# A change to a kernel

A Trainium2 kernel in raw Bass for eight cores. Each change is traced through the code before it is run; then its result is given, and at the end why.

## The inputs

From the reference program:

~~~python
D_MODEL = 1024
BATCH = 16
SEQ = 2048
DEPTH = 2
MEM_LEN = 256
N_MIXERS = 2
N_RET_LAYERS = (DEPTH + 1) // 2
N_CONV_LAYERS = DEPTH // 2
MIX_WIDTH = 2 * D_MODEL
XATTN_HEADS = 4
XATTN_WIDTH = MIX_WIDTH // 4
XATTN_HEAD_DIM = XATTN_WIDTH // XATTN_HEADS
BRANCH_WIDTH = MIX_WIDTH - XATTN_WIDTH
RET_HEADS = 8
RET_QK_DIM = D_MODEL // RET_HEADS
RET_V_DIM = BRANCH_WIDTH // RET_HEADS
CHUNK = 128
CONV_WIDTH = 31
ROPE_BASE = 10000.0
EPS = 1e-6
RET_IN_WIDTH = 2 * D_MODEL + BRANCH_WIDTH + XATTN_WIDTH + MIX_WIDTH
CONV_IN_WIDTH = 2 * BRANCH_WIDTH + XATTN_WIDTH + MIX_WIDTH
def setup_inputs(seed: int = 0) -> dict:
    key = jax.random.key(seed)
    ks = jax.random.split(key, 20)
    f32 = jnp.float32
    nrm = lambda k, shape, scale: jax.random.normal(k, shape, f32) * scale
    x = jax.random.normal(ks[0], (BATCH, SEQ, D_MODEL), f32)
    mem = jax.random.normal(ks[1], (BATCH, MEM_LEN, D_MODEL), f32)
    offset = jax.random.randint(ks[2], (BATCH, 1), 0, 1024, dtype=jnp.int32)
    positions = offset + jnp.arange(SEQ, dtype=jnp.int32)[None, :]
    return {
        "x": x,
        "mem": mem,
        "positions": positions,
        "mem_norm_g": 1.0 + nrm(ks[3], (D_MODEL,), 0.02),
        "w_mem_kv": nrm(ks[4], (D_MODEL, 2 * XATTN_WIDTH), D_MODEL ** -0.5),
        "norm_pre_g": 1.0 + nrm(ks[5], (DEPTH, D_MODEL), 0.02),
        "norm_post_g": 1.0 + nrm(ks[6], (DEPTH, D_MODEL), 0.02),
        "ret_w_in": nrm(ks[7], (N_RET_LAYERS, D_MODEL, RET_IN_WIDTH), D_MODEL ** -0.5),
        "ret_w_out": nrm(ks[8], (N_RET_LAYERS, MIX_WIDTH, D_MODEL), MIX_WIDTH ** -0.5),
        "conv_w_in": nrm(ks[9], (N_CONV_LAYERS, D_MODEL, CONV_IN_WIDTH), D_MODEL ** -0.5),
        "conv_dw_w": nrm(ks[10], (N_CONV_LAYERS, CONV_WIDTH, BRANCH_WIDTH), CONV_WIDTH ** -0.5),
        "conv_dw_b": nrm(ks[11], (N_CONV_LAYERS, BRANCH_WIDTH), 0.02),
        "conv_ln_g": 1.0 + nrm(ks[12], (N_CONV_LAYERS, BRANCH_WIDTH), 0.02),
        "conv_ln_b": nrm(ks[13], (N_CONV_LAYERS, BRANCH_WIDTH), 0.02),
        "conv_w_out": nrm(ks[14], (N_CONV_LAYERS, MIX_WIDTH, D_MODEL), MIX_WIDTH ** -0.5),
    }
~~~

## The kernel

This version passes the check below. Parts that the changes do not touch are left out, as marked.

~~~python
import math
import numpy as np
from contextlib import ExitStack
import concourse.bass as bass
import concourse.mybir as mybir
from concourse.bass_utils import run_bass_kernel_spmd
F32 = mybir.dt.float32
BF16 = mybir.dt.bfloat16
I32 = mybir.dt.int32
AF = mybir.ActivationFunctionType
ALU = mybir.AluOpType
AX = mybir.AxisListType
D = 1024
MEM = 256
EPS = 1e-6
NH = 8
DV = 192
BW = 1536
CW = 31
NCH = 4
T = NCH * 128
RET_IN = 6144
CONV_IN = 5632
KB = 1024
RW = T + 28
MAGIC = 12582912.0
TWO_PI = 2.0 * math.pi
L0_ORDER = list(range(12))
L1_ORDER = [0, 3, 1, 4, 2, 5, 6, 7, 8, 9, 10]
# ... lines 30 to 37 left out
    def up(self, name, key):
        self.total[name] = self.total.get(name, 0) + 1
        self.now[name, key] = self.total[name]
    def at(self, name, key):
        return 1 if self.known is None else self.known[name, key]
    def full(self, key):
        return (0, 1) if self.known is None else self.known_banks[key][:2]
    def empty(self, key):
        return (0, 1) if self.known is None else self.known_banks[key][2:]
# ... lines 47 to 59 left out
    mask = causal[:, None, :] * (g ** -128.0)[None, :, None]
    c["c_mask"] = mask.astype(np.float32)
    xi = g[:, None] ** (idx[None, :] + 1.0)
    c["c_xi"] = np.ascontiguousarray(np.broadcast_to(xi[None], (128, NH, 128))).astype(np.float32)
    zs = (g[None, :] ** (127.0 - idx[:, None])) * (128.0 ** -0.5)
# ... lines 65 to 74 left out
def emit(nc, N, nseq, seqlen):
    ngs = seqlen // T
    ng = nseq * ngs
    ntok = nseq * seqlen
    ncht = ntok // 128
    consts, cdec = make_consts()
    def din(name, shape, dt=F32):
        return nc.dram_tensor(name, list(shape), dt, kind="ExternalInput").ap()
    x_d = din("x", [ntok, D])
    mem_d = din("mem", [nseq * MEM, D])
    pos_d = din("pos", [128, ncht], I32)
    wkv_d = din("w_mem_kv", [D, D])
    w_in_d = [din("ret_w_in", [D, RET_IN]), din("conv_w_in", [D, CONV_IN])]
    w_out_d = [din("ret_w_out", [2048, D]), din("conv_w_out", [2048, D])]
    gmem_d = din("g_mem", [128, 8])
    gpre_d = din("g_pre", [128, 2, 8])
    gpost_d = din("g_post", [128, 2, D])
    dw_d = din("dw_w", [128, 12 * 32])
    dwb_d = din("dw_b", [128, 12])
    lng_d = din("ln_g", [128, 12])
    lnb_d = din("ln_b", [128, 12])
    cd = {k: din(k, v.shape) for k, v in consts.items()}
    out_d = nc.dram_tensor("out", [ntok, D], F32, kind="ExternalOutput").ap()
    wkv_s = nc.dram_tensor("wkv_s", [2, 128, 8, 512], BF16).ap()
    win_s = [nc.dram_tensor("win0_s", [12, 128, 8, 512], BF16).ap(),
# ... lines 100 to 106 stand in the diff
        def sem(name):
            return st.enter_context(nc.semaphore(name))
        X = sb("X", [128, NCH, D], F32)
        hb = [sb(f"hb{i}", [128, D], BF16) for i in range(2)]
        junk = sb("junk", [128, D], BF16)
        hT = sb("hT", [128, 8, T], BF16)
# ... lines 113 to 115 left out
        def a16(off, n):
            return arena[:, off // 2: off // 2 + n]
        def a32(off, n):
            return arena32[:, off // 4: off // 4 + n]
# ... lines 120 to 135 left out
        RSTD = a32(32 * KB, T)
        NMR = a32(34 * KB, T)
        VAR = a32(36 * KB, T)
# ... lines 139 to 151 stand in the diff
        gluT = sb("gluT", [128, 12, T + 32], BF16)
        ident = sb("ident", [128, 128], BF16)
        ones = sb("ones", [128, 128], BF16)
        invf = sb("invf", [128, 64], F32)
        mask = sb("mask", [128, NH, 128], F32)
        xi = sb("xi", [128, NH, 128], F32)
        zs = sb("zs", [128, NH], F32)
        gmem = sb("gmem", [128, 8], F32)
        gpre = sb("gpre", [128, 2, 8], F32)
        gpost = sb("gpost", [128, 2, D], F32)
        WD = sb("WD", [128, 12, 8, 4, 32], BF16)
        dwb = sb("dwb", [128, 12], F32)
        lng = sb("lng", [128, 12], F32)
        lnb = sb("lnb", [128, 12], F32)
        mhalf = sb("mhalf", [128, 4], F32)
# ... lines 167 to 173 stand in the diff
        psum = st.enter_context(nc.psum_tensor("psum", [128, 8, 512], F32))
        psum16 = psum.bitcast(BF16)
        def bank(i):
            return psum[:, i, :]
        def bank16(i):
            return psum16[:, i, :]
        def o_part(ob, n):
            return bank(ob + n // 2)[:, (n % 2) * DV:(n % 2) * DV + DV]
        def cell(i, n):
            return small[:, 4 * i:4 * i + n]
        n_ss = [cell(0 + i, 4) for i in range(2)]
        n_rs = [cell(2 + i, 4) for i in range(2)]
        m_ss = [cell(4 + i, 1) for i in range(2)]
        m_rs = [cell(6 + i, 1) for i in range(2)]
# ... lines 188 to 195 stand in the diff
        s_cast = {}
        for b in range(2):
            s_cast["kv", b] = sem(f"wkv_cast{b}")
        for L, order in ((0, L0_ORDER), (1, L1_ORDER)):
            for b in order:
                s_cast["in", L, b] = sem(f"win{L}_cast{b}")
            for b in range(2):
                s_cast["out", L, b] = sem(f"wout{L}_cast{b}")
        s_ws = [sem(f"ws_in{i}") for i in range(3)]
# ... lines 205 to 212 stand in the diff
        s_sq = sem("square_sum")
        s_ms = sem("mean_square")
        s_rstd = sem("rstd")
        s_hb = sem("normed_row")
        s_qk = sem("rotated_tile")
        s_stbf = sem("state_bf")
# ... lines 219 to 227 stand in the diff
        s_lst = sem("ln_sum")
        s_ln = sem("ln_stat")
        s_std = sem("ln_std")
# ... lines 231 to 256 left out
        def full(key):
            b, n = N.full(key)
            return s_full[b], n
# ... lines 260 to 266 stand in the diff
            def tensor_program(t):
# ... lines 268 to 270 left out
                def fill(key, b, pair=False):
                    banks = (b, b + 1) if pair else (b,)
                    for i in {owed[x] for x in banks if x in owed}:
                        t.wait_ge(s_free[i[0]], i[1])
                    freed[b] += 1
                    for x in banks:
                        owed[x] = (b, freed[b])
                    filled[banks[-1]] += 1
                    N.banks[key] = (banks[-1], filled[banks[-1]], b, freed[b])
                def mm(out, pairs):
                    ins = None
                    for i, (l, r) in enumerate(pairs):
                        ins = t.matmul(out, lhsT=l, rhs=r, start=(i == 0), stop=(i == len(pairs) - 1))
                    return ins
                def transposes(b, src, n):
                    ins = None
                    for k in range(n):
                        ins = t.transpose(out=bank16(b)[:, k * 128:(k + 1) * 128],
                                          in_=src[:, k * 128:(k + 1) * 128], identity=ident[:])
                    return ins
# ... lines 291 to 379 left out
                def tail(g, c):
                    t.wait_ge(*empty(("o", g, c, 0)))
                    t.wait_ge(*empty(("o", g, c, 1)))
                    for p in range(2):
# ... lines 384 to 406 stand in the diff
                        for nb in range(2):
                            ins = mm(bank(b0 + nb), [(yT[:, m, c * 128:(c + 1) * 128], Wo[nb][:, m, :])
# ... lines 409 to 425 left out
                def up_and_gate(g, cb):
                    i, s = cb // 4, cb % 4
                    for kind, wk, b in (("u", ("in1", g, i), 2 * (cb % 2)), ("g", ("in1", g, 3 + i), 2 * (cb % 2) + 1)):
                        if s == 0:
                            t.wait_ge(*w_in(wk))
                        fill((kind, g, cb), b)
                        mm(bank(b), [(WS[w_slot(wk)][:, k, s * 128:(s + 1) * 128], hT[:, k, :]) for k in range(8)]
# ... lines 433 to 439 stand in the diff
                    for q in range(8):
                        for c in range(4):
                            ins = t.matmul(bank(b)[32 * c:32 * c + 32, :], lhsT=WD[:, cb, q, c, :],
                                           rhs=R[cb % 2][:, c, 4 * q:4 * q + T], start=(q == 0), stop=(q == 7))
                    ins.then_inc(s_full[b], 1)
                def ln_sums(g, cb):
                    if cb == 0:
                        fill(("lm", g), 6)
                        fill(("lq", g), 7)
                    t.wait_ge(s_yb, N.at("yb", (g, cb, 0)))
                    t.matmul(bank(6), lhsT=ones[:], rhs=ybb[cb % 2], start=(cb == 0), stop=(cb == 11)
                             ).then_inc(s_full[6] if cb == 11 else s_lst, 1)
                    if cb < 11:
                        N.up("lst", (g, cb, 0))
                    t.wait_ge(s_yb, N.at("yb", (g, cb, 1)))
                    t.matmul(bank(7), lhsT=ones[:], rhs=ysqb[cb % 2], start=(cb == 0), stop=(cb == 11)
                             ).then_inc(s_full[7] if cb == 11 else s_lst, 1)
                    if cb < 11:
                        N.up("lst", (g, cb, 1))
                def layer1(g, gs):
# ... lines 460 to 472 stand in the diff
                t.wait_ge(s_ident, 32)
                for s, gs_ in seqs:
                    mem_kv(s)
                    for g in gs_:
                        layer0(g, g - gs_[0])
# ... lines 478 to 519 stand in the diff
                        v.tensor_scalar(out=m_rs[mc], in0=m_ss[mc], scalar1=1.0 / D, scalar2=EPS,
                                        op0=ALU.mult, op1=ALU.add).then_inc(s_ms, 1)
                        N.up("ms", ("mem", s, mc))
# ... lines 523 to 532 left out
                def norm(L, g):
# ... lines 534 to 538 left out
                    for c in range(NCH):
                        b = N.full(("tr", L, g, c))[0]
                        v.wait_ge(*full(("tr", L, g, c)))
                        v.tensor_tensor(out=hT[:, :, c * 128:(c + 1) * 128],
                                        in0=bank16(b).rearrange("p (k t) -> p k t", k=8),
                                        in1=gpre[:, L, :].unsqueeze(2).broadcast_to([128, 8, 128]), op=ALU.mult
# ... lines 545 to 551 stand in the diff
                        v.wait_ge(*full(("qk", g, blk, c)))
                        if i >= 2:
                            v.wait_ge(s_qk, N.at("qk", (g,) + tiles[i - 2]))
# ... lines 555 to 612 left out
                def tail(g, c):
                    for p in range(2):
                        v.wait_ge(*empty(("ont", g, c, p)))
                        v.wait_ge(*empty(("fm", 0, g, 19)))
                        v.tensor_tensor(out=yT[:, 6 * p:6 * p + 6, c * 128:(c + 1) * 128],
                                        in0=ontT[:, 6 * p:6 * p + 6, :],
                                        in1=yT[:, 6 * p:6 * p + 6, c * 128:(c + 1) * 128], op=ALU.mult
# ... lines 620 to 639 stand in the diff
                        v.wait_ge(s_sq, N.at("sq", ("op", L, g, c, 1)))
                        v.tensor_tensor(out=o_rs[c], in0=o_ss[c][:, 0:1], in1=o_ss[c][:, 1:2], op=ALU.add
                                        ).then_inc(s_stat, 1)
# ... lines 643 to 654 left out
                        v.scalar_tensor_tensor(out=X[:, c, :], in0=otmp, scalar=o_rs[c], in1=X[:, c, :],
                                               op0=ALU.mult, op1=ALU.add).then_inc(s_res, 1)
                        N.up("res", (L, g, c))
# ... lines 658 to 663 stand in the diff
                        N.up("stat", ("zero", g))
                        v.wait_ge(s_stat, N.at("stat", ("zero", g)))
# ... lines 666 to 676 left out
                def layer1(g, gs):
# ... lines 678 to 704 left out
                    for cb in range(12):
# ... lines 706 to 714 left out
                        v.wait_ge(*empty(("fm", 1, g, 4 + cb)))
                        v.tensor_tensor(out=yT[:, cb, :], in0=ab[cb % 2], in1=yT[:, cb, :], op=ALU.mult
                                        ).then_inc(s_yt, 1)
# ... lines 718 to 726 stand in the diff
            @block.scalar
            def scalar_program(a):
                prior = {}
                def square(out, in_, accum, key):
                    if "sq" in prior:
                        a.wait_ge(s_sq, N.at("sq", prior["sq"]))
                    ins = a.activation(out=out, in_=in_, func=AF.Square, accum_out=accum)
# ... lines 734 to 750 stand in the diff
                        square(junk[:], X[:, mc, :], m_ss[mc], ("mem", s, mc))
                        a.wait_ge(s_rstd, N.at("rstd", ("mem", s, mc)))
# ... lines 753 to 820 left out
                def tail(g, c):
                    for p in range(2):
                        b = N.full(("ont", g, c, p))[0]
                        a.wait_ge(*full(("ont", g, c, p)))
                        if c:
                            a.wait_ge(s_yt, N.at("yt", (0, g, c - 1, p)))
                        a.activation(out=ontT[:, 6 * p:6 * p + 6, :],
# ... lines 828 to 841 stand in the diff
                        a.wait_ge(*full(("op", L, g, c)))
                        for nb in range(2):
                            square(junk[:, 0:512], bank(b0 + nb), o_ss[c][:, nb:nb + 1], ("op", L, g, c, nb))
                def layer0(g, gs):
# ... lines 846 to 851 stand in the diff
                    for c in range(1, NCH):
# ... lines 853 to 857 left out
                    mem_attn(0, g)
# ... lines 859 to 865 stand in the diff
                            a.wait_ge(*full(("g", g, cb)))
# ... lines 867 to 874 stand in the diff
                                         ).then_inc(s_free[b], 1)
                            a.wait_ge(*empty(("cv", g, cb)))
# ... lines 877 to 892 left out
                    for j in range(4, 20):
                        feature_major(1, g, j, j + 1)
                        cb = j - 4
                        if cb < 12:
                            a.wait_ge(s_z, N.at("z", (g, cb, 1)))
                            if cb >= 2:
                                a.wait_ge(s_yt, N.at("yt", (1, g, cb - 2)))
                            a.activation(out=ab[cb % 2], in_=zb[cb % 2], func=AF.Silu, scale=lng[:, cb:cb + 1],
                                         bias=lnb[:, cb:cb + 1]).then_inc(s_act, 1)
# ... lines 902 to 912 stand in the diff
            @block.gpsimd
            def pool_program(p):
                p.dma_start(out=ident[:], in_=cd["c_ident"]).then_inc(s_ident, 16)
                p.dma_start(out=ones[:], in_=cd["c_ones"]).then_inc(s_ident, 16)
                p.dma_start(out=eye32, in_=cd["c_eye32"]).then_inc(s_taps, 16)
                p.dma_start(out=dws, in_=dw_d).then_inc(s_taps, 16)
                p.memset(mhalf[:], -0.5).then_inc(s_fill, 1)
# ... lines 920 to 937 stand in the diff
                    N.up("rstd", key)
                def out_proj(L, g):
                    for c in range(NCH):
# ... lines 941 to 946 stand in the diff
                                in1=eye32.unsqueeze(1).broadcast_to([128, 12 * 32, 32]), op=ALU.mult
                                ).then_inc(s_fill, 1)
                N.up("fill", "taps")
                p.wait_ge(s_fill, N.at("fill", "taps"))
# ... lines 951 to 959 stand in the diff
                                p.tensor_tensor(out=dst[:, c, (blk % 2) * 512:(blk % 2) * 512 + 512],
                                                in0=t1b[c % 2], in1=t2b[c % 2], op=ALU.add).then_inc(s_qk, 1)
                                N.up("qk", (g, blk, c))
                        if g == gs_[0]:
                            if g:
                                p.wait_ge(s_stbf, N.at("stbf", (g, 0, 1)))
                            p.memset(state_bf[:], 0.0).then_inc(s_fill, 1)
                            N.up("fill", ("stbf", g))
                            p.wait_ge(s_fill, N.at("fill", ("stbf", g)))
                        for c in range(NCH):
                            half(g, c, 0)
                            half(g, c, 1)
                        out_proj(0, g)
                        power(n_rs[1], 4, (1, g))
                        if g == gs_[0]:
                            if g:
                                p.wait_ge(s_hist, N.at("hist", g - 1))
                            p.memset(gluT[:, :, 0:30], 0.0).then_inc(s_fill, 1)
                            N.up("fill", ("glu", g))
# ... lines 979 to 987 stand in the diff
                    i = issued[0]
# ... lines 989 to 1002 left out
                def wo_prefetch(L, g):
                    for nb in range(2):
                        q.wait_ge(s_cast["out", L, nb], 16)
                        if L == 0:
                            q.wait_ge(*full(("d", g, NCH - 1, 1, 1)))
# ... lines 1008 to 1040 stand in the diff
                        tok0 = g * T
                        for c in range(NCH):
                            if g > gs_[0] or (s and c >= 2):
                                q.wait_ge(s_xs[c], 16 * g)
                            elif c < 2:
# ... lines 1046 to 1063 stand in the diff
                            w_issue()
                        wo_prefetch(1, g)
# ... lines 1066 to 1083 left out
    mem = np.ascontiguousarray(inputs["mem"][sl]).reshape(-1, D)
    pos = np.ascontiguousarray(inputs["positions"][sl]).reshape(-1)
    ncht = pos.shape[0] // 128
# ... lines 1087 to 1123 left out
~~~

## The check

Each version is built for the chip and then run in the instruction-level simulator with its race detector on. The run must end, and the outputs must be finite and agree with the reference within bounds. A version can fail by a data race, a semaphore race, a deadlock, NaN or inf, wrong values, a read of memory that it has not written, or a refusal by the build. The simulator fills memory that was never written with NaN and refuses most reads of bytes that still belong to an earlier tile.

## Change 1, to the kernel above

~~~diff
--- before.py
+++ after.py
@@ -100,7 +100,7 @@
              nc.dram_tensor("win1_s", [11, 128, 8, 512], BF16).ap()]
     wout_s = [nc.dram_tensor("wout0_s", [2, 128, 16, 512], BF16).ap(),
               nc.dram_tensor("wout1_s", [2, 128, 16, 512], BF16).ap()]
-    rope_s = nc.dram_tensor("rope_s", [3, 128, ncht, 64], F32).ap()
+    glu_s = nc.dram_tensor("glu_s", [12, 128, T + 32], BF16).ap()
     with ExitStack() as st:
         def sb(name, shape, dtype):
             return st.enter_context(nc.sbuf_tensor(name, list(shape), dtype))
@@ -139,13 +139,11 @@
         zb = [a32((38 + 2 * i) * KB, T) for i in range(2)]
         ab = [a16((42 + i) * KB, T) for i in range(2)]
         R = [a16(38 * KB + 4 * RW * 2 * i, 4 * RW).rearrange("p (c w) -> p c w", c=4) for i in range(2)]
-        xtmp = a32(52 * KB, T)
-        rinv = a32(54 * KB, T)
+        Pb = [a16((52 + 2 * i) * KB, 4 * MEM).rearrange("p (h m) -> p h m", h=4) for i in range(2)]
         dws = a32(54 * KB, 12 * 32)
         eye32 = a32(54 * KB + 1536, 32)
         xqT = sb("xqT", [128, 4, T], BF16)
         yT = sb("yT", [128, 16, T], BF16)
-        pT = [sb(f"pT{i}", [128, T], BF16) for i in range(2)]
         ontT = sb("ontT", [128, 12, 128], BF16)
         state = sb("state", [128, NH, DV], F32)
         state_bf = sb("state_bf", [128, NH, DV], BF16)
@@ -167,7 +165,7 @@
         rope = sb("rope", [128, 3, NCH, 64], F32)
         posi = sb("posi", [128, ncht], I32)
         posf = sb("posf", [128, ncht], F32)
-        ang, red, rt = [a32(i * KB, NCH * 64).rearrange("p (c d) -> p c d", c=NCH) for i in range(3)]
+        ang, rt, red_s, red_c = [a32((47 + i) * KB, NCH * 64).rearrange("p (c d) -> p c d", c=NCH) for i in range(4)]
         memkT = sb("memkT", [128, 4, MEM], BF16)
         memv = sb("memv", [128, 2, 512], BF16)
         small = sb("small", [128, 256], F32)
@@ -188,8 +186,11 @@
         o_ss = [cell(8 + i, 2) for i in range(NCH)]
         o_rs = [cell(12 + i, 1) for i in range(NCH)]
         r_sm, r_sq, r_mu, r_rs, r_nm = [[cell(16 + 8 * j + i, 4) for i in range(8)] for j in range(5)]
+        p_mx, p_nm, p_sm, p_rs = [[cell(56 + 2 * j + i, 4) for i in range(2)] for j in range(4)]
+        PT = hT
         s_full = [sem(f"bank_full{b}") for b in range(8)]
         s_free = [sem(f"bank_free{b}") for b in range(8)]
+        s_early = sem("first_consts_in")
         s_const = sem("consts_in")
         s_ident = sem("ident_ones_in")
         s_taps = sem("taps_in")
@@ -205,8 +206,6 @@
         s_wo = [sem(f"wo_in{i}") for i in range(2)]
         s_x = [sem(f"x_in{i}") for i in range(NCH)]
         s_xs = [sem(f"x_out{i}") for i in range(NCH)]
-        s_ropest = sem("rope_out")
-        s_ropeld = sem("rope_in")
         s_ang = sem("rope_angle")
         s_sin = sem("rope_sin")
         s_fill = sem("constant_fill")
@@ -219,9 +218,12 @@
         s_stat = sem("vector_stat")
         s_nm = sem("minus_mean")
         s_yt = sem("y_block")
+        s_max = sem("softmax_minus_max")
+        s_prob = sem("softmax_prob")
         s_res = sem("residual")
         s_z = sem("z_step")
         s_act = sem("ln_silu")
+        s_glu = [sem(f"glu_out{i}") for i in range(2)]
         s_rep = [sem(f"glu_copies{i}") for i in range(2)]
         s_hist = sem("glu_history")
         s_yb = sem("y_bf")
@@ -260,7 +262,7 @@
         def empty(key):
             b, n = N.empty(key)
             return s_free[b], n
-        n_const = 11 * 16
+        n_const = 7 * 16
         seqs = [(s, list(range(s * ngs, (s + 1) * ngs))) for s in range(nseq)]
         with nc.Block() as block:
             @block.tensor
@@ -384,23 +386,45 @@
                         fill(("ont", g, c, p), 2)
                         transposes(2, ONb[c % 2][:, 768 * p:768 * p + 768], 6).then_inc(s_full[2], 1)
                 def mem_attn(L, g):
+                    def scores(c):
+                        for i in range(2):
+                            b = 2 * (c % 2) + i
+                            fill(("ms", L, g, c, i), b)
+                            for h in (2 * i, 2 * i + 1):
+                                ins = t.matmul(bank(b)[:, (h % 2) * MEM:(h % 2) * MEM + MEM],
+                                               lhsT=xqT[:, h, c * 128:(c + 1) * 128], rhs=memkT[:, h, :],
+                                               start=True, stop=True)
+                            ins.then_inc(s_full[b], 1)
+                    def prob_transposes(c):
+                        b = 4 + c % 2
+                        t.wait_ge(s_prob, N.at("prob", (L, g, c)))
+                        fill(("pt", L, g, c), b)
+                        transposes(b, Pb[c % 2].rearrange("p h m -> p (h m)"), 8).then_inc(s_full[b], 1)
                     t.wait_ge(*empty(("fm", L, g, 3)))
+                    scores(0)
+                    scores(1)
+                    prob_transposes(0)
+                    scores(2)
+                    prob_transposes(1)
+                    scores(3)
+                    prob_transposes(2)
+                    prob_transposes(3)
+                    for c in range(NCH):
+                        t.wait_ge(*empty(("pt", L, g, c)))
                     for hd in range(4):
-                        for mc in range(2):
-                            fill(("ms", L, g, hd, mc), mc)
-                            t.matmul(bank(mc), lhsT=memkT[:, hd, mc * 128:(mc + 1) * 128], rhs=xqT[:, hd, :],
-                                     start=True, stop=True).then_inc(s_full[mc], 1)
-                        for mc in range(2):
-                            t.wait_ge(*empty(("ms", L, g, hd, mc)))
-                        fill(("mo", L, g, hd), 2)
-                        mm(bank(2), [(memv[:, mc, hd * 128:(hd + 1) * 128], pT[mc][:]) for mc in range(2)]
-                           ).then_inc(s_full[2], 1)
-                        fill(("mz", L, g, hd), 3)
-                        mm(bank(3), [(ones[:], pT[mc][:]) for mc in range(2)]).then_inc(s_full[3], 1)
+                        b = 6 + hd % 2
+                        fill(("mo", L, g, hd), b)
+                        mm(bank(b), [(memv[:, mc, hd * 128:(hd + 1) * 128], PT[:, 2 * hd + mc, :]) for mc in range(2)]
+                           ).then_inc(s_full[b], 1)
                 def out_proj(L, g):
                     for nb in range(2):
                         t.wait_ge(s_wo[nb], 16 * (2 * g + L + 1))
-                    t.wait_ge(s_yt, N.at("yt", (L, g, "end")))
+                    if L == 0:
+                        t.wait_ge(s_yt, N.at("yt", (0, g, NCH - 1, 1)))
+                    else:
+                        t.wait_ge(s_yt, N.at("yt", (1, g, 11)))
+                    for hd in range(4):
+                        t.wait_ge(*empty(("mo", L, g, hd)))
                     for c in range(NCH):
                         b0 = 4 + 2 * (c % 2)
                         fill(("op", L, g, c), b0, pair=True)
@@ -433,7 +457,7 @@
                            ).then_inc(s_full[b], 1)
                 def conv(g, cb):
                     b = 4 + cb % 2
-                    t.wait_ge(s_rep[cb % 2], 256 * (6 * g + cb // 2 + 1))
+                    t.wait_ge(s_rep[cb % 2], 64 * (6 * g + cb // 2 + 1))
                     if g == 0 and cb == 0:
                         t.wait_ge(s_fill, N.at("fill", "taps"))
                     fill(("cv", g, cb), b)
@@ -460,13 +484,13 @@
                     norm(1, g)
                     for c in range(NCH):
                         t.wait_ge(*empty(("tr", 1, g, c)))
-                    for step in range(15):
+                    for step in range(16):
                         if step < 12:
                             up_and_gate(g, step)
-                        if 0 <= step - 2 < 12:
-                            conv(g, step - 2)
                         if 0 <= step - 3 < 12:
-                            ln_sums(g, step - 3)
+                            conv(g, step - 3)
+                        if 0 <= step - 4 < 12:
+                            ln_sums(g, step - 4)
                     feature_major(1, g)
                     mem_attn(1, g)
                     out_proj(1, g)
@@ -478,42 +502,37 @@
                         layer1(g, g - gs_[0])
             @block.vector
             def vector_program(v):
-                def rope_tables():
-                    v.wait_ge(s_const, n_const)
-                    v.tensor_copy(out=posf[:], in_=posi[:]).then_inc(s_ang, 1)
-                    N.up("ang", "posf")
-                    v.wait_ge(s_ang, N.at("ang", "posf"))
-                    for g in range(ng):
-                        if g:
-                            v.wait_ge(s_ang, N.at("ang", (g - 1, 0, 4)))
-                        v.tensor_tensor(out=ang[:], in0=posf[:, g * NCH:(g + 1) * NCH].unsqueeze(2).broadcast_to([128, NCH, 64]),
-                                        in1=invf[:].unsqueeze(1).broadcast_to([128, NCH, 64]), op=ALU.mult
+                def rope_angles(g):
+                    if g == 0:
+                        v.tensor_copy(out=posf[:], in_=posi[:]).then_inc(s_ang, 1)
+                        N.up("ang", "posf")
+                        v.wait_ge(s_ang, N.at("ang", "posf"))
+                    v.tensor_tensor(out=ang[:], in0=posf[:, g * NCH:(g + 1) * NCH].unsqueeze(2).broadcast_to([128, NCH, 64]),
+                                    in1=invf[:].unsqueeze(1).broadcast_to([128, NCH, 64]), op=ALU.mult
+                                    ).then_inc(s_ang, 1)
+                    N.up("ang", (g, "ang"))
+                    v.wait_ge(s_ang, N.at("ang", (g, "ang")))
+                    for which, shift, red in ((1, 0.0, red_s), (0, math.pi / 2, red_c)):
+                        v.tensor_scalar(out=red[:], in0=ang[:], scalar1=shift, scalar2=1.0 / TWO_PI,
+                                        op0=ALU.add, op1=ALU.mult).then_inc(s_ang, 1)
+                        N.up("ang", (g, which, 0))
+                        v.wait_ge(s_ang, N.at("ang", (g, which, 0)))
+                        v.tensor_scalar(out=rt[:], in0=red[:], scalar1=MAGIC, scalar2=None, op0=ALU.add
                                         ).then_inc(s_ang, 1)
-                        N.up("ang", (g, "ang"))
-                        v.wait_ge(s_ang, N.at("ang", (g, "ang")))
-                        for which, shift in ((1, 0.0), (0, math.pi / 2)):
-                            before = (g, 1) if which == 0 else (g - 1, 0)
-                            if before[0] >= 0:
-                                v.wait_ge(s_sin, N.at("sin", before))
-                            v.tensor_scalar(out=red[:], in0=ang[:], scalar1=shift, scalar2=1.0 / TWO_PI,
-                                            op0=ALU.add, op1=ALU.mult).then_inc(s_ang, 1)
-                            N.up("ang", (g, which, 0))
-                            v.wait_ge(s_ang, N.at("ang", (g, which, 0)))
-                            v.tensor_scalar(out=rt[:], in0=red[:], scalar1=MAGIC, scalar2=None, op0=ALU.add
-                                            ).then_inc(s_ang, 1)
-                            N.up("ang", (g, which, 1))
-                            v.wait_ge(s_ang, N.at("ang", (g, which, 1)))
-                            v.tensor_scalar(out=red[:], in0=rt[:], scalar1=-MAGIC, scalar2=-TWO_PI,
-                                            op0=ALU.add, op1=ALU.mult).then_inc(s_ang, 1)
-                            N.up("ang", (g, which, 2))
-                            v.wait_ge(s_ang, N.at("ang", (g, which, 2)))
-                            v.scalar_tensor_tensor(out=rt[:], in0=ang[:], scalar=shift, in1=red[:],
-                                                   op0=ALU.add, op1=ALU.add).then_inc(s_ang, 1)
-                            N.up("ang", (g, which, 3))
-                            v.wait_ge(s_ang, N.at("ang", (g, which, 3)))
-                            v.tensor_scalar(out=red[:], in0=rt[:], scalar1=3.14159, scalar2=-3.14159,
-                                            op0=ALU.min, op1=ALU.max).then_inc(s_ang, 1)
-                            N.up("ang", (g, which, 4))
+                        N.up("ang", (g, which, 1))
+                        v.wait_ge(s_ang, N.at("ang", (g, which, 1)))
+                        v.tensor_scalar(out=red[:], in0=rt[:], scalar1=-MAGIC, scalar2=-TWO_PI,
+                                        op0=ALU.add, op1=ALU.mult).then_inc(s_ang, 1)
+                        N.up("ang", (g, which, 2))
+                        v.wait_ge(s_ang, N.at("ang", (g, which, 2)))
+                        v.scalar_tensor_tensor(out=rt[:], in0=ang[:], scalar=shift, in1=red[:],
+                                               op0=ALU.add, op1=ALU.add).then_inc(s_ang, 1)
+                        N.up("ang", (g, which, 3))
+                        v.wait_ge(s_ang, N.at("ang", (g, which, 3)))
+                        v.tensor_scalar(out=red[:], in0=rt[:], scalar1=3.14159, scalar2=-3.14159,
+                                        op0=ALU.min, op1=ALU.max).then_inc(s_ang, 1)
+                        N.up("ang", (g, which, 4))
+                        v.wait_ge(s_ang, N.at("ang", (g, which, 4)))
                 def mem_kv(s):
                     for mc in range(2):
                         v.wait_ge(s_sq, N.at("sq", ("mem", s, mc)))
@@ -545,7 +564,7 @@
                                         ).then_inc(s_free[b], 1)
                 def rotate(g):
                     cosb, sinb, nsinb = rope[:, 0], rope[:, 1], rope[:, 2]
-                    v.wait_ge(s_ropeld, 16 * (g + 1))
+                    v.wait_ge(s_sin, N.at("sin", (g, 2)))
                     tiles = [(blk, c) for blk in range(4) for c in range(NCH)]
                     for i, (blk, c) in enumerate(tiles):
                         b = N.full(("qk", g, blk, c))[0]
@@ -620,20 +639,43 @@
                                         ).then_inc(s_yt, 1)
                         N.up("yt", (0, g, c, p))
                 def mem_attn(L, g):
+                    def maximum(c):
+                        for i in range(2):
+                            b = N.full(("ms", L, g, c, i))[0]
+                            v.wait_ge(*full(("ms", L, g, c, i)))
+                            ins = v.tensor_reduce(out=p_mx[c % 2][:, 2 * i:2 * i + 2],
+                                                  in_=bank(b).rearrange("p (h m) -> p h m", h=2), axis=AX.X, op=ALU.max)
+                        ins.then_inc(s_stat, 1)
+                        N.up("stat", ("mx", L, g, c))
+                        v.wait_ge(s_stat, N.at("stat", ("mx", L, g, c)))
+                        v.tensor_scalar(out=p_nm[c % 2], in0=p_mx[c % 2], scalar1=-(128.0 ** -0.5), scalar2=None,
+                                        op0=ALU.mult).then_inc(s_max, 1)
+                        N.up("max", (L, g, c))
+                    def normalise(c):
+                        v.wait_ge(*empty(("ms", L, g, c, 0)))
+                        v.wait_ge(*empty(("ms", L, g, c, 1)))
+                        v.reciprocal(out=p_rs[c % 2], in_=p_sm[c % 2]).then_inc(s_stat, 1)
+                        N.up("stat", ("rs", L, g, c))
+                        v.wait_ge(s_stat, N.at("stat", ("rs", L, g, c)))
+                        for h in range(4):
+                            ins = v.tensor_scalar(out=Pb[c % 2][:, h, :], in0=Pb[c % 2][:, h, :],
+                                                  scalar1=p_rs[c % 2][:, h:h + 1], scalar2=None, op0=ALU.mult)
+                        ins.then_inc(s_prob, 1)
+                        N.up("prob", (L, g, c))
+                    maximum(0)
+                    maximum(1)
+                    normalise(0)
+                    maximum(2)
+                    normalise(1)
+                    maximum(3)
+                    normalise(2)
+                    normalise(3)
+                    v.wait_ge(*empty(("fm", L, g, 19)))
                     for hd in range(4):
-                        b = N.full(("mz", L, g, hd))[0]
-                        v.wait_ge(*full(("mz", L, g, hd)))
-                        v.reciprocal(out=rinv[:], in_=bank(b)).then_inc(s_free[b], 1)
-                        v.wait_ge(*empty(("mz", L, g, hd)))
                         b = N.full(("mo", L, g, hd))[0]
                         v.wait_ge(*full(("mo", L, g, hd)))
-                        v.tensor_tensor(out=xtmp[:], in0=bank(b), in1=rinv[:], op=ALU.mult).then_inc(s_free[b], 1)
-                        v.wait_ge(*empty(("mo", L, g, hd)))
-                        v.wait_ge(*empty(("fm", L, g, 19)))
-                        v.tensor_tensor(out=yT[:, 12 + hd, :], in0=xtmp[:], in1=yT[:, 12 + hd, :], op=ALU.mult
-                                        ).then_inc(s_yt, 1)
-                        N.up("yt", (L, g, "end" if hd == 3 else ("mem", hd)))
-                        v.wait_ge(s_yt, N.at("yt", (L, g, "end" if hd == 3 else ("mem", hd))))
+                        v.tensor_tensor(out=yT[:, 12 + hd, :], in0=bank(b), in1=yT[:, 12 + hd, :], op=ALU.mult
+                                        ).then_inc(s_free[b], 1)
                 def out_proj(L, g):
                     for c in range(NCH):
                         b0 = 4 + 2 * (c % 2)
@@ -658,6 +700,9 @@
                 def layer0(g, gs):
                     norm(0, g)
                     rotate(g)
+                    if g + 1 < ng:
+                        v.wait_ge(s_qk, N.at("qk", (g, 3, NCH - 1)))
+                        rope_angles(g + 1)
                     if gs == 0:
                         v.wait_ge(s_fill, N.at("fill", ("stbf", g)))
                         v.memset(state[:], 0.0).then_inc(s_stat, 1)
@@ -718,9 +763,12 @@
                         N.up("yt", (1, g, cb))
                     mem_attn(1, g)
                     out_proj(1, g)
-                rope_tables()
+                v.wait_ge(s_early, 64)
+                rope_angles(0)
                 for s, gs_ in seqs:
                     mem_kv(s)
+                    if s == 0:
+                        v.wait_ge(s_const, n_const)
                     for g in gs_:
                         layer0(g, g - gs_[0])
                         layer1(g, g - gs_[0])
@@ -734,17 +782,14 @@
                     ins.then_inc(s_sq, 1)
                     N.up("sq", key)
                     prior["sq"] = key
-                def rope_tables():
-                    for g in range(ng):
-                        if g:
-                            a.wait_ge(s_ropest, 16 * g)
-                        for which in (1, 0):
-                            a.wait_ge(s_ang, N.at("ang", (g, which, 4)))
-                            a.activation(out=rope[:, which], in_=red[:], func=AF.Sin).then_inc(s_sin, 1)
-                            N.up("sin", (g, which))
-                        a.wait_ge(s_sin, N.at("sin", (g, 1)))
-                        a.mul(out=rope[:, 2], in_=rope[:, 1], mul=-1.0).then_inc(s_sin, 1)
-                        N.up("sin", (g, 2))
+                def rope_sines(g):
+                    for which, red in ((1, red_s), (0, red_c)):
+                        a.wait_ge(s_ang, N.at("ang", (g, which, 4)))
+                        a.activation(out=rope[:, which], in_=red[:], func=AF.Sin).then_inc(s_sin, 1)
+                        N.up("sin", (g, which))
+                    a.wait_ge(s_sin, N.at("sin", (g, 1)))
+                    a.mul(out=rope[:, 2], in_=rope[:, 1], mul=-1.0).then_inc(s_sin, 1)
+                    N.up("sin", (g, 2))
                 def mem_kv(s):
                     for mc in range(2):
                         a.wait_ge(s_x[mc], 16 * (1 + s * (1 + ngs)))
@@ -828,14 +873,31 @@
                                      in_=bank16(b)[:, 0:768].rearrange("p (m t) -> p m t", m=6), func=AF.Copy
                                      ).then_inc(s_free[b], 1)
                 def mem_attn(L, g):
-                    for hd in range(4):
-                        for mc in range(2):
-                            b = N.full(("ms", L, g, hd, mc))[0]
-                            a.wait_ge(*full(("ms", L, g, hd, mc)))
-                            if hd:
-                                a.wait_ge(*full(("mz", L, g, hd - 1)))
-                            a.activation(out=pT[mc][:], in_=bank(b), func=AF.Exp, scale=128.0 ** -0.5
-                                         ).then_inc(s_free[b], 1)
+                    def exps(c):
+                        a.wait_ge(s_max, N.at("max", (L, g, c)))
+                        if c >= 2:
+                            a.wait_ge(*full(("pt", L, g, c - 2)))
+                        for h in range(4):
+                            b = N.full(("ms", L, g, c, h // 2))[0]
+                            ins = a.activation(out=Pb[c % 2][:, h, :], in_=bank(b)[:, (h % 2) * MEM:(h % 2) * MEM + MEM],
+                                               func=AF.Exp, scale=128.0 ** -0.5, bias=p_nm[c % 2][:, h:h + 1],
+                                               accum_out=p_sm[c % 2][:, h:h + 1])
+                            if h % 2:
+                                ins.then_inc(s_free[b], 1)
+                    def keep_transposed(c):
+                        b = N.full(("pt", L, g, c))[0]
+                        a.wait_ge(*full(("pt", L, g, c)))
+                        a.activation(out=PT[:, :, c * 128:(c + 1) * 128],
+                                     in_=bank16(b).rearrange("p (x t) -> p x t", x=8), func=AF.Copy
+                                     ).then_inc(s_free[b], 1)
+                    exps(0)
+                    exps(1)
+                    keep_transposed(0)
+                    exps(2)
+                    keep_transposed(1)
+                    exps(3)
+                    keep_transposed(2)
+                    keep_transposed(3)
                 def out_proj(L, g):
                     for c in range(NCH):
                         b0 = 4 + 2 * (c % 2)
@@ -846,6 +908,8 @@
                     norm(0, g)
                     values(g)
                     feature_major(0, g, 0, 20)
+                    if g + 1 < ng:
+                        rope_sines(g + 1)
                     head(g, 0)
                     half(g, 0, 0, gs)
                     half(g, 0, 1, gs)
@@ -859,7 +923,7 @@
                     out_proj(0, g)
                 def layer1(g, gs):
                     norm(1, g)
-                    for step in range(14):
+                    for step in range(15):
                         if step < 12:
                             cb = step
                             b = N.full(("g", g, cb))[0]
@@ -867,8 +931,8 @@
                             if cb >= 2:
                                 a.wait_ge(*empty(("u", g, cb - 2)))
                             a.activation(out=sigb[cb % 2], in_=bank(b), func=AF.Sigmoid).then_inc(s_free[b], 1)
-                        if step >= 2:
-                            cb = step - 2
+                        if step >= 3:
+                            cb = step - 3
                             b = N.full(("cv", g, cb))[0]
                             a.wait_ge(*full(("cv", g, cb)))
                             a.activation(out=convT[:, cb, :], in_=bank(b), func=AF.Identity, bias=dwb[:, cb:cb + 1]
@@ -902,11 +966,12 @@
                             N.up("act", (g, cb))
                     mem_attn(1, g)
                     out_proj(1, g)
-                a.wait_ge(s_const, n_const)
-                a.wait_ge(s_ident, 32)
-                rope_tables()
+                rope_sines(0)
                 for s, gs_ in seqs:
                     mem_kv(s)
+                    if s == 0:
+                        a.wait_ge(s_const, n_const)
+                        a.wait_ge(s_ident, 32)
                     for g in gs_:
                         layer0(g, g - gs_[0])
                         layer1(g, g - gs_[0])
@@ -920,18 +985,17 @@
                 N.up("fill", "mhalf")
                 p.memset(gluT[:, :, T + 30:T + 32], 0.0).then_inc(s_fill, 1)
                 N.up("fill", "last_tap")
-                for b in range(2):
-                    p.dma_start(out=wkv_s[b], in_=wkv_d.rearrange("(k p) n -> p k n", p=128)[:, :, b * 512:b * 512 + 512]
-                                ).then_inc(s_cast["kv", b], 16)
-                for L, order in ((0, L0_ORDER), (1, L1_ORDER)):
-                    for b in order:
-                        p.dma_start(out=win_s[L][b],
-                                    in_=w_in_d[L].rearrange("(k p) n -> p k n", p=128)[:, :, b * 512:b * 512 + 512]
-                                    ).then_inc(s_cast["in", L, b], 16)
-                    for b in range(2):
-                        p.dma_start(out=wout_s[L][b],
-                                    in_=w_out_d[L].rearrange("(k p) n -> p k n", p=128)[:, :, b * 512:b * 512 + 512]
-                                    ).then_inc(s_cast["out", L, b], 16)
+                units = [("kv", 0, b) for b in range(2)] + [("in", 0, b) for b in L0_ORDER] + \
+                        [("out", 0, b) for b in range(2)] + [("in", 1, b) for b in L1_ORDER] + \
+                        [("out", 1, b) for b in range(2)]
+                dst_of = {"kv": [wkv_s], "in": win_s, "out": wout_s}
+                src_of = {"kv": [wkv_d], "in": w_in_d, "out": w_out_d}
+                def casts(i, j):
+                    for kind, L, b in units[i:j]:
+                        done = s_cast["kv", b] if kind == "kv" else s_cast[kind, L, b]
+                        p.dma_start(out=dst_of[kind][L][b],
+                                    in_=src_of[kind][L].rearrange("(k p) n -> p k n", p=128)[:, :, b * 512:b * 512 + 512]
+                                    ).then_inc(done, 16)
                 def power(x, n, key):
                     p.wait_ge(s_ms, N.at("ms", key))
                     p.tensor_tensor(out=x, in0=x, in1=mhalf[:, 0:n], op=ALU.pow).then_inc(s_rstd, 1)
@@ -941,6 +1005,7 @@
                         power(o_rs[c], 1, ("op", L, g, c))
                 def half(g, c, hh):
                     power(r_rs[2 * c + hh], 4, ("o", g, 2 * c + hh))
+                casts(0, 5)
                 p.wait_ge(s_taps, 32)
                 p.tensor_tensor(out=WD[:].rearrange("p b q c i -> p (b q c) i"),
                                 in0=dws.unsqueeze(2).broadcast_to([128, 12 * 32, 32]),
@@ -951,9 +1016,13 @@
                 for s, gs_ in seqs:
                     for mc in range(2):
                         power(m_rs[mc], 1, ("mem", s, mc))
+                    if s == 0:
+                        casts(5, 8)
                     for g in gs_:
                         power(n_rs[0], 4, (0, g))
                         for blk in range(4):
+                            if g == 0:
+                                casts(8 + 5 * blk, 13 + 5 * blk)
                             dst = Qb if blk < 2 else Kb
                             for c in range(NCH):
                                 p.wait_ge(*empty(("qk", g, blk, c)))
@@ -979,9 +1048,12 @@
                         out_proj(1, g)
             @block.sync
             def sync_program(q):
-                for dst, src in ((invf, cd["c_invf"]), (mask, cd["c_mask"]), (xi, cd["c_xi"]),
-                                 (zs, cd["c_zs"]), (gmem, gmem_d), (gpre, gpre_d), (gpost, gpost_d),
-                                 (dwb, dwb_d), (lng, lng_d), (lnb, lnb_d), (posi, pos_d)):
+                for dst, src in ((posi, pos_d), (invf, cd["c_invf"]), (gmem, gmem_d), (gpre, gpre_d)):
+                    q.dma_start(out=dst[:], in_=src).then_inc(s_early, 16)
+                for mc in range(2):
+                    q.dma_start(out=X[:, mc, :], in_=mem_d[mc * 128:(mc + 1) * 128, :]).then_inc(s_x[mc], 16)
+                for dst, src in ((mask, cd["c_mask"]), (xi, cd["c_xi"]), (zs, cd["c_zs"]), (gpost, gpost_d),
+                                 (dwb, dwb_d), (lng, lng_d), (lnb, lnb_d)):
                     q.dma_start(out=dst[:], in_=src).then_inc(s_const, 16)
                 issued = [0]
                 def w_issue():
@@ -1008,33 +1080,32 @@
                         else:
                             q.wait_ge(s_z, N.at("z", (g, 7 if nb == 0 else 11, 0)))
                         q.dma_start(out=Wo[nb], in_=wout_s[L][nb]).then_inc(s_wo[nb], 16)
-                def copies(g, cb):
+                def glu_out(g, cb):
                     q.wait_ge(*empty(("u", g, cb)))
                     if cb == 0:
                         if g % ngs:
                             q.wait_ge(s_hist, N.at("hist", g - 1))
                         else:
                             q.wait_ge(s_fill, N.at("fill", ("glu", g)))
+                    q.dma_start(out=glu_s[cb], in_=gluT[:, cb, :]).then_inc(s_glu[cb % 2], 16)
+                def copies(g, cb):
+                    q.wait_ge(s_glu[cb % 2], 16 * (6 * g + cb // 2 + 1))
                     if cb >= 2:
                         q.wait_ge(*full(("cv", g, cb - 2)))
                     elif g:
                         q.wait_ge(s_yt, N.at("yt", (1, g - 1, 11)))
-                    for c in range(4):
-                        for r in range(4):
-                            q.dma_start(out=R[cb % 2][32 * r:32 * r + 32, c, :],
-                                        in_=gluT[32 * c:32 * c + 32, cb, r:r + RW]).then_inc(s_rep[cb % 2], 16)
+                    for r in range(4):
+                        q.dma_start(out=R[cb % 2][32 * r:32 * r + 32, :, :],
+                                    in_=glu_s[cb].rearrange("(c i) w -> i c w", c=4)[:, :, r:r + RW]
+                                    ).then_inc(s_rep[cb % 2], 16)
                 for _ in range(3):
                     w_issue()
-                for g in range(ng):
-                    q.wait_ge(s_sin, N.at("sin", (g, 2)))
-                    q.dma_start(out=rope_s[:, :, g * NCH:(g + 1) * NCH, :].rearrange("w p c d -> p w c d"), in_=rope[:]
-                                ).then_inc(s_ropest, 16)
                 for s, gs_ in seqs:
-                    for mc in range(2):
-                        if s:
+                    if s:
+                        for mc in range(2):
                             q.wait_ge(s_xs[mc], 16 * s * ngs)
-                        q.dma_start(out=X[:, mc, :], in_=mem_d[s * MEM + mc * 128:s * MEM + (mc + 1) * 128, :]
-                                    ).then_inc(s_x[mc], 16)
+                            q.dma_start(out=X[:, mc, :], in_=mem_d[s * MEM + mc * 128:s * MEM + (mc + 1) * 128, :]
+                                        ).then_inc(s_x[mc], 16)
                     w_issue()
                     w_issue()
                     for g in gs_:
@@ -1046,18 +1117,15 @@
                                 q.wait_ge(s_hb, N.at("hb", ("mem", s, c)))
                             q.dma_start(out=X[:, c, :], in_=x_d[tok0 + c * 128:tok0 + (c + 1) * 128, :]
                                         ).then_inc(s_x[c], 16)
-                        if g == 0:
-                            q.wait_ge(s_ropest, 16 * ng)
-                        else:
-                            q.wait_ge(*empty(("qk", g - 1, 3, NCH - 1)))
-                        q.dma_start(out=rope[:], in_=rope_s[:, :, g * NCH:(g + 1) * NCH, :].rearrange("w p c d -> p w c d")
-                                    ).then_inc(s_ropeld, 16)
                         for _ in range(12):
                             w_issue()
                         wo_prefetch(0, g)
-                        for cb in range(12):
-                            copies(g, cb)
-                            if cb % 4 == 2:
+                        for step in range(13):
+                            if step < 12:
+                                glu_out(g, step)
+                            if step >= 1:
+                                copies(g, step - 1)
+                            if step in (3, 7, 11):
                                 w_issue()
                                 w_issue()
                         for _ in range(5):
~~~

### Trace

1. The diff, hunk by hunk.
- `rope_s` goes and DRAM `glu_s` [12,128,T+32] comes.
- Arena: `xtmp`, `rinv` and `pT` go. `Pb` takes 52 to 56 KiB, and `ang, rt, red_s, red_c` move to 47 to 51 KiB.
- New cells `p_mx, p_nm, p_sm, p_rs`, and `PT = hT`. New semaphores `s_early`, `s_max`, `s_prob`, `s_glu`. `n_const` becomes 112.
- Tensor: `mem_attn` is rewritten (banks 0-3, 4-5, 6-7), as are the waits of `out_proj`. `conv` waits 64 per block, and the lags of `conv` and `ln_sums` grow by one.
- Vector: `rope_angles(g)` per group, and a softmax with its maximum. Scalar: `rope_sines(g)`, `exps`, `keep_transposed`, lag 3.
- Pool: the casts become `units` with `casts(i, j)` called in slices.
- Sync: early constants, the first mem load, `glu_out` and `copies` through DRAM, `w_issue` at steps 3, 7, 11.

2. Cells. `cell(56 + 2 * j + i, 4)` reaches index 56+6+1 = 63, columns 252 to 255 of `small` [128,256]. The r_ cells end at index 16+32+7 = 55. No overlap.

3. Constants. Vector waits `s_early` at 64, which is four DMAs (posi, invf, gmem, gpre) of 16 each. `n_const = 7 * 16` matches the seven left on `s_const`. `rope_angles(0)` reads `posi` and `invf`, both early. The mem norm is given `gmem`, also early. Vector and Scalar take `s_const` after `mem_kv(0)` and before `layer0`. Part of `mem_kv` is left out; the printed part uses only immediates.

4. Rope. Is `rope` overwritten while `rotate(g)` reads it? Vector issues `rope_angles(g + 1)` behind rotate and behind `v.wait_ge(s_qk, N.at("qk", (g, 3, NCH - 1)))`. Scalar waits `s_ang` (g+1, which, 4) before each sine, so the rotation's reads are past. `rotate(g)` waits `s_sin` (g, 2), the last of three writes. What else lies at 47 to 51 KiB in layer 0 is in the left-out lines 120 to 135, so that overlap stays open. R ends at 38912 + 2*4320 = 47552 bytes, below 47 KiB = 48128.

5. `glu_s`. `glu_out(g, cb)` stores 16 on `s_glu[cb%2]`, and `copies` waits `16 * (6 * g + cb // 2 + 1)`.
- cb=0, g=0: 16. cb=6: 64. cb=11: 96. g=1, cb=0: 112, after six stores per parity. The counts agree.
- Can two stores share the semaphore in flight? `glu_out(cb+2)` is issued at step cb+2, after `copies(cb)` at step cb+1 has waited the full count. No.
- The load puts row 32c+i, columns r.., into `R[32r+i, c]`, as the sixteen old copies did. Four loads give 64, matching `conv`.
- Column T+31 is now read too; the `last_tap` memset fills T+30 to T+31, and sync waits a later `s_fill` count.
- Reuse in the next group: the loads of group g raise `s_rep`, `conv` waits it, and a later u bank's release gates the next `glu_out`. Ordered.

6. Steps of layer 1. Sync step s stores block s and loads s-1, needing cv(s-3). Tensor runs conv(s-3) at step s after `up_and_gate(s)`, needing load s-3, issued at sync step s-2. At step 3 sync issues two weights after `copies(2)`, which needs cv(0) of tensor step 3; tensor needs the new block at step 4. Steps 7 and 11 go likewise with cv(4) and cv(8), and step 12 needs cv(9). No cycle among these.

7. Attention banks and cells. Scores c=0 fill banks 0 and 1, c=1 banks 2 and 3; c=2 refills 0 and 1 after Scalar frees them at odd h. Vector reads a bank before `s_max`, Scalar after it.
- `p_nm[0]` is rewritten by `maximum(2)`, which follows `normalise(0)`, whose waits on both ms banks put `exps(0)` in the past.
- `p_sm[0]` is rewritten by `exps(2)` after `s_max` (2), which follows the reciprocal of c=0.
- `p_rs[0]` is rewritten after `exps(2)`, which waited pt 0, which waited `s_prob` 0.
- `Pb[0]` is rewritten after `full(("pt", L, g, 0))`. Tensor, Vector and Scalar orders interleave without a cycle: pt(1) needs normalise(1), which precedes maximum(3), which needs scores(3).

8. `PT = hT`. `keep_transposed` waits the pt fill, issued behind the feature matmuls that read `hT`. The Trainium skill states that matmuls start and complete in program order, so those reads are over. The next norm writes `hT` after tr transposes, which stand behind the mo matmuls. `Pb[1]` overlies `dws` and `eye32`; Pool waits `s_fill` "taps" before the mem power that Scalar waits for.

9. `out_proj`. It waits yt (0, g, 3, 1) or (1, g, 11) for blocks 0 to 11, and `empty` of all four mo fills for blocks 12 to 15; the vector multiply raises that release as it writes `yT`. Complete.

10. Casts. Does every unit get issued? The list holds 2 kv, then 12 from `L0_ORDER` (14), 2 out of layer 0 (16), 11 from `L1_ORDER` (27), 2 out of layer 1 (29). So indices run 0 to 28, and index 28 is `("out", 1, 1)`.
- Calls: `casts(0, 5)`, `casts(5, 8)`, then `casts(8 + 5 * blk, 13 + 5 * blk)` for blk 0 to 3: 8-12, 13-17, 18-22, 23-27.
- The last slice is `units[23:28]`, ending at index 27, `("out", 1, 0)`. Index 28 is never issued. `casts` is a new name, so unchanged left-out lines cannot call it, and the old loops are deleted.

11. Consequence. In group 0, `wo_prefetch(1, 0)` at nb=1 runs `q.wait_ge(s_cast["out", L, nb], 16)` on `s_cast["out", 1, 1]`, which only the missing cast raises. The value stays 0 and the sync queue stops there. Tensor in `out_proj(1, 0)` waits `s_wo[1]` at 16 * (0 + 1 + 1) = 32, gets only 16 from layer 0, and stops. The other engines stop behind it.

12. Weighing. Steps 2, 3 and 5 to 9 close on printed lines; the arena overlap in step 4 is open but only possible. The missing 29th cast is certain on every schedule and is met in the first group's second layer. The run is expected to hang rather than produce values, with sync waiting for the second half of `wout1_s`.

Verdict before the run: it deadlocks (chance of passing: 3 in 100).

### Result

The version deadlocked.

~~~text
DeadlockException: Deadlock detected!
simulate(): machine quiescent with 5 timeline(s) still parked — deadlock:
  Core 0: SP is stuck at I-28488 (EventSemaphore, just before kernel.py:1082): wout1_cast1 (Sem148) is 0 and must be >= 16. Nothing found on this core adds to it.
  Core 0: ACT is stuck at I-23656 (EventSemaphore, just before kernel.py:781): bank_full5 (Sem105) is 25 and must be >= 26. PE I-2204 (Matmult, kernel.py:285) would add 1, but comes 39 instructions after I-2165, where PE is stuck; 184 more instructions would add to it.
  Core 0: DVE is stuck at I-18366 (EventSemaphore, just before kernel.py:683): square_sum (Sem165) is 26 and must be >= 28. ACT I-23658 (Activation, kernel.py:781) would add 1, but comes 2 instructions after I-23656, where ACT is stuck; 233 more instructions would add to it.
  Core 0: PE is stuck at I-2165 (EventSemaphore, just after kernel.py:285): wo_in1 (Sem153) is 16 and must be >= 32. SP I-28490 (DMACopy, kernel.py:1082) would add 16, but comes 2 instructions after I-28488, where SP is stuck; 14 more instructions would add to it.
  Core 0: PL is stuck at I-27789 (EventSemaphore, just before kernel.py:1001): mean_square (Sem166) is 16 and must be >= 17. DVE I-18369 (TensorScalarPtr, kernel.py:687) would add 1, but comes 3 instructions after I-18366, where DVE is stuck; 131 more instructions would add to it.
~~~

## Trying a fix

Steps 10 and 11 found this: SP waits for wout1_cast1 at 16, its value is 0 and nothing adds to it, because units[28] is never cast; PE's wo_in1 at 16 of 32 follows. The slices must reach 29, so casts(5, 9) takes one more and the later four shift by one.

~~~diff
--- before.py
+++ after.py
@@ -1018,10 +1018,10 @@
                         power(m_rs[mc], 1, ("mem", s, mc))
                     if s == 0:
-                        casts(5, 8)
+                        casts(5, 9)
                     for g in gs_:
                         power(n_rs[0], 4, (0, g))
                         for blk in range(4):
                             if g == 0:
-                                casts(8 + 5 * blk, 13 + 5 * blk)
+                                casts(9 + 5 * blk, 14 + 5 * blk)
                             dst = Qb if blk < 2 else Kb
                             for c in range(NCH):
~~~

The slices become 0-4, 5-8, 9-13, 14-18, 19-23 and 24-28: all 29 units, each once, in the same order, so every cast semaphore reaches 16. No cast is issued later in Pool's program than before, so no new wait cycle arises. What remains is what the hang hid: groups 1 to 7 and the second layer's output. The arena at 47 to 51 KiB also rests on left-out lines. A pass is likely. Chance of passing: 82 in 100.

The patched version passed the check.

The run confirms that with `casts(5, 9)` and `casts(9 + 5 * blk, 14 + 5 * blk)` the kernel ends with right values and no race reported; the patched version was not run on a chip. It cures the fault: all 29 units are issued once, in the same order. It adds no wait and gives up no part of the change, and the slices stay at five casts per `blk`. The printed lines show no other place to mend.

## Why change 1 failed

The deciding rule comes from the code and the message: a wait whose only increment is never issued cannot end, in whatever order the engines run. Before the change a loop over the two `kv` blocks, and the loops inside `for L, order in ((0, L0_ORDER), (1, L1_ORDER)):`, issued every block, so no count of items had to be right. A chip would hang as well: the Trainium skill's page on debugging hangs lists unsatisfiable semaphore waits among the usual causes at kernel level.

The trace in hindsight. The forecast before the run was right. Step 10 decided it by counting 29 units against slices ending at index 27, and step 11 named the SP wait and PE's stop as the message has them. Step 1 is wrong in one detail: it lists `pT` under the arena, though the removed line `pT = [sb(f"pT{i}", [128, T], BF16) for i in range(2)]` gave it tensors of its own. Step 12 says too much when it has steps 3, 6 and 8 close on printed lines. Step 3 rested in part on left-out lines of `mem_kv`, step 6 on the left-out body of `w_issue`, and step 8 on Tensor's left-out layer 0 for the order of the matmuls that read `hT`. Step 4 left the overlap at 47 to 51 KiB open because the arena lines are left out. The patched version keeps those placements and passed, so the check found no race there.

To carry over. When a loop that issues every item is replaced by hand-numbered slices of a list, count the list and check that the union of the slices reaches the last index, since a wait elsewhere may depend on that one item.
